# A change to a kernel

A Trainium2 kernel in raw Bass. Each change is traced through the code before it is run; then its result is given, and at the end why.

## The inputs

From the reference program:

~~~python
D_MODEL = 1024
BATCH = 1
SEQ = 256
DEPTH = 2
DEC_BATCH = 8
DEC_SEQ = 4
PAST_LEN = 2048
PAGE_SIZE = 128
N_MIXERS = 4
GROUP_W = D_MODEL // N_MIXERS
MIX_W = N_MIXERS * GROUP_W
HEAD_DIM = 64
N_HEADS = GROUP_W // HEAD_DIM
SSM_STATE = 64
SSM_GROUPS = 2
CONV_W = 4
D_FF = ((8 * D_MODEL // 3 + 127) // 128) * 128
CHUNK = 64
EPS = 1e-6
ROPE_BASE = 10000.0
RET_IN = 4 * GROUP_W
SSM_CONV_CH = GROUP_W + 2 * SSM_GROUPS * SSM_STATE
SSM_IN = GROUP_W + SSM_CONV_CH + N_HEADS
GDN_CONV_CH = 3 * GROUP_W
GDN_IN = GDN_CONV_CH + GROUP_W + 2 * N_HEADS
MLSTM_IN = 4 * GROUP_W + 2 * N_HEADS
IN_DIM = RET_IN + SSM_IN + GDN_IN + MLSTM_IN
kernel_name = "hymba_four_recurrent_group_decoder_step"
~~~

The reference program's inputs, by name, type and shape:

~~~text
x_prompt: float32 [1, 256, 1024]
x_sample: float32 [8, 4, 1024]
state_ret: float32 [2, 8, 4, 64, 64]
state_ssm: float32 [2, 8, 4, 64, 64]
state_ssm_conv: float32 [2, 8, 3, 512]
state_gdn: float32 [2, 8, 4, 64, 64]
state_gdn_conv: float32 [2, 8, 3, 768]
state_mlstm_C: float32 [2, 8, 4, 64, 64]
state_mlstm_n: float32 [2, 8, 4, 64]
state_mlstm_m: float32 [2, 8, 4]
w_in: float32 [2, 1024, 3860]
w_out: float32 [2, 1024, 1024]
norm_sandwich: float32 [2, 6, 1024]
ffn_w_gate: float32 [2, 2, 1024, 2816]
ffn_w_up: float32 [2, 2, 1024, 2816]
ffn_w_down: float32 [2, 2, 2816, 1024]
ret_norm: float32 [2, 256]
ssm_conv_w: float32 [2, 4, 512]
ssm_conv_b: float32 [2, 512]
ssm_dt_bias: float32 [2, 4]
ssm_A_log: float32 [2, 4]
ssm_D: float32 [2, 4]
ssm_norm: float32 [2, 256]
gdn_conv_w: float32 [2, 4, 768]
gdn_dt_bias: float32 [2, 4]
gdn_A_log: float32 [2, 4]
gdn_norm: float32 [2, 256]
mlstm_i_bias: float32 [2, 4]
mlstm_f_bias: float32 [2, 4]
mlstm_norm: float32 [2, 256]
~~~

## The kernel

This version passes the check below. Parts that the changes do not touch are left out, as marked.

~~~python
from contextlib import ExitStack
import numpy as np
import concourse.bass as bass
from concourse import mybir
F32 = mybir.dt.float32
F32R = mybir.dt.float32r
ALU = mybir.AluOpType
ACT = mybir.ActivationFunctionType
AX = mybir.AxisListType.X
P = 128
D = 1024
KT = D // P
SEQ = 256
# ... lines 14 to 17 left out
T = SEQ + NS
# ... lines 19 to 43 left out
NC = len(CONV_T)
# ... lines 45 to 47 left out
RING = 4
SLOT = KT * 256
DOWN = (8, 8, 6)
PAIRS = FT // 2
FFN_SLOTS = 2 * PAIRS + 4 * len(DOWN)
N_IN = len(BLOCKS)
POS_FFN = (0, FFN_SLOTS + N_IN + 4)
POS_IN = FFN_SLOTS
POS_OUT = POS_IN + N_IN
# ... lines 57 to 61 left out
Y_CREDIT = 4
FREE = 1
def constants():
# ... lines 65 to 107 left out
    pos = np.concatenate([np.arange(SEQ), PAST + np.arange(NS) % LS]).astype(np.float32)
# ... lines 109 to 126 left out
    c["ret_decs"] = np.broadcast_to(np.exp(LS * lg), (P, H))
# ... lines 128 to 146 left out
    sign = np.ones((P, 5, H))
# ... lines 148 to 195 left out
def trunk_kernel(nc, I, O):
    ctx = ExitStack()
    with ctx:
        named = {}
        def sb(name, shape):
            return ctx.enter_context(nc.sbuf_tensor(name, shape, F32))
# ... lines 202 to 204 left out
        def sem(name):
            if name not in named:
                named[name] = ctx.enter_context(nc.semaphore(name))
            return named[name]
# ... lines 209 to 213 left out
        y, yR = sb2("y", [P, KT, T])
        ring, ringR = sb2("ring", [P, RING, SLOT])
        rrow = sb("rrow", [P, T])
        lnr = sb("lnr", [P, T])
        ssum = sb("ssum", [P, T])
        sq = sb("sq", [P, 2, T])
        sg = sb("sg", [P, 2, T])
# ... lines 221 to 227 stand in the diff
        wg2 = sb("wg2", [P, DEPTH, KT, 20])
        wgf, wgfR = sb2("wg", [P, KT * 20 + P - 20])
        wghf = sb("wgh", [P, KT * 20 + P - 20])
        wg, wgR, wgh = (v[:, 0:KT * 20].rearrange("p (k n) -> p k n", k=KT) for v in (wgf, wgfR, wghf))
        gb2 = sb("gb2", [P, DEPTH, 20])
        al2 = sb("al2", [P, DEPTH, 12])
        sd2 = sb("sd2", [P, DEPTH, H])
        gbias = sb("gbias", [P, 20])
        alog = sb("alog", [P, 12])
        epsc = sb("epsc", [P, 1])
        gain_rows = rrow[0:96, 0:P]
# ... lines 239 to 264 left out
        last = sb("last", [P, NC, 27])
# ... lines 266 to 278 left out
        accB, accC, prodB = (er[:, :, :].rearrange("p a n -> p (a n)")[:, n * T:(n + 1) * T] for n in range(3))
# ... lines 280 to 284 left out
        aH, mH, urow = mrows[0:H, 0, :], mrows[0:H, 2, :], mrows[:, 1, :]
        r2row, r2rowR = sb2("r2row", [P, T])
        mL, mPv = rrow[0:H, :], lnr[0:H, :]
        mR = urow[0:H, :]
# ... lines 289 to 292 left out
        mm = sb("mm", [H, DEPTH, NB])
# ... lines 294 to 300 left out
        kb = sq
        ctmp = part(arena, NC * (3 + SEQ) + NC * NB * (3 + LS), NC, NB, LS)
        C4 = sg[:, :, :].rearrange("p a t -> p (a t)")[:, 0:NC * NS].rearrange("p (c b t) -> p c b t", c=NC, b=NB)
        Bb = Vg
        xtok_s = big[:, 0:11, :].rearrange("p k t -> p (k t)")[:, 0:3 * D].rearrange("p (c n) -> p c n", c=3)
# ... lines 306 to 316 left out
        at2 = ssum[:, 3 * HD:3 * HD + NS]
        tm2 = ssum[:, 3 * HD + NS:4 * HD]
        cols = sb("cols", [P, 10])
        tokm = part(ssum, HD, 2, HD)
# ... lines 321 to 333 left out
        VW2 = ssum[:, 0:HD]
# ... lines 335 to 339 left out
        ps = ctx.enter_context(nc.psum_tensor("ps", [P, 8, 512], F32))
# ... lines 341 to 343 left out
        ident, ones, bdones = C("ident"), C("ones"), C("bdones")
# ... lines 345 to 354 left out
        def head_sel(part_, h):
            return headR[part_, h:h + 1].broadcast_to([NS + H, P])
# ... lines 357 to 367 left out
        def bc(ap, dim, n):
            a = ap.unsqueeze(dim)
            s = list(a.shape)
            s[dim] = n
            return a.broadcast_to(s)
# ... lines 373 to 382 left out
        QT = {"gdn": 0, "ssd": 11, "ret": 14, "ml": 22}
        KTL = {"gdn": 2, "ssd": 10, "ret": 16, "ml": 24}
        VTL = {"gdn": 4, "ssd": 8, "ret": 18, "ml": 26}
        GATE = {"gdn": 6, "ssd": 12, "ret": 20, "ml": 28}
        DC = {"ssd": 0, "gdn": 4, "ml": 8}
        HW = {m: (HE if m == "ml" else HD) for m in MIX}
        NORM = {"ret": 0, "ssd": 2, "gdn": 4, "ml": 6}
        LOW = [VTL["ret"], VTL["ret"] + 1, VTL["ssd"], VTL["ssd"] + 1, VTL["gdn"], VTL["gdn"] + 1, QT["gdn"], QT["gdn"] + 1]
        def pair(ap, n0, n1):
            return ap[:, n0:n1, :].rearrange("p k t -> p (k t)")
# ... lines 393 to 399 stand in the diff
            return rows(gq if a == 0 else 1 - gq)
        def slot_of(m, b, a):
            return 2 * b + a if m == "ssd" else 2 * a + b
        def rows(b):
            return slice(b * HD, (b + 1) * HD)
        def toks(h):
            return slice(h * NS, (h + 1) * NS)
# ... lines 407 to 409 left out
        HEAD = (POS_FFN[0], POS_IN, POS_FFN[1])
        def high(pos):
            if pos == POS_OUT:
                return wout
            if POS_OUT < pos < POS_FFN[1]:
                return whighR[:, (pos - POS_OUT) % 2]
            return whead if pos in HEAD else whighR[:, pos % 2]
        w_in_s = [sem(f"weights_loaded_{s}") for s in range(RING)]
# ... lines 418 to 421 left out
        def added(l, post, m):
            return 1 + (l * 3 + post) * (KT - 1) + m
        def used(l, pos):
            for f in range(2):
                n = pos - POS_FFN[f]
                if 0 <= n < 2 * PAIRS:
                    return (up_used if n % 2 else gate_used)(l, f, n // 2)
                if 2 * PAIRS <= n < FFN_SLOTS:
                    mp, part = divmod(n - 2 * PAIRS, 3)
                    if part < 2:
                        return sem("down_part_done"), l * 16 + f * 8 + 2 * mp + part + 1
                    return sem("post_product_done"), l * 24 + 16 * f + 2 * mp + 2
            if pos < POS_OUT:
                return sem("proj_done"), l * NPT + 2 * (pos - POS_IN) + 2
            return sem("post_product_done"), l * 24 + 8 + 2 * (pos - POS_OUT) + 2
        def ring_pos(l, pos):
            s, i = pos % RING, pos // RING
            per = PER_SLOT - (1 if s == (POSITIONS - 1) % RING else 0)
            return s, (l * per + i + 1) * 16
# ... lines 441 to 443 left out
        def _(sp):
# ... lines 445 to 447 left out
            def load(l, pos, rows, src, free=None):
                if free is None:
                    if pos >= RING:
                        free = used(l, pos - RING)
                    elif l:
                        free = used(l - 1, POSITIONS - RING + pos if pos < RING - 1 else POSITIONS - RING - 1)
                    else:
                        free = sem("y_done"), Y_CREDIT
                hold(*free)
                s = pos % RING
                sp.dma_start(ring[:, s, 0:rows * 256].rearrange("p (k n) -> p k n", k=rows),
                             src).then_inc(w_in_s[s], 16)
            def ffn(l, f):
# ... lines 461 to 463 left out
                pos = POS_FFN[f]
# ... lines 465 to 479 left out
            def mixer_states(l):
                def store_samples(name, sx, done):
                    for b in range(NB):
                        sp.dma_start(O[name][bass.ds(l, 1), b].rearrange("o h d e -> d (o h) e"),
                                     sx[rows(b % 2), b // 2, :, 0:HD]).then_inc(done, 16)
# ... lines 485 to 509 left out
            for l in range(DEPTH):
# ... lines 511 to 515 left out
                for i in range(4):
                    load(l, POS_OUT + i, KT, wo[:, :, 256 * i:256 * i + 256])
# ... lines 518 to 524 left out
            ys = O["y_sample"].rearrange("b t d -> (b t) d")
            for c, (o, L) in enumerate(CH):
                sp.wait_ge(sem("x_out_read"), c + 1)
                sp.dma_start((yp[c] if c < 2 else ys)[:, 512:D], xtok_s[0:L, c, 512:D]).then_inc(sem("y_stored"), 16)
        @block.tensor
        def _(pe):
            def mm(out, lhsT, rhs, start=True, stop=True, **k):
                return pe.matmul(out, lhsT, rhs, start=start, stop=stop, **k)
            def tr(out, in_):
                return pe.transpose(out, in_, ident[0:in_.shape[0], 0:in_.shape[0]])
# ... lines 535 to 540 left out
            def first(l, tr, base, outs, dones):
                def cols(k, t):
                    return slice(k * 256 + t * P, k * 256 + t * P + P)
                def part(k):
                    for t in range(2):
                        mm(outs[0][t], high(base)[:, cols(k, t)], hdnR[:, k, :], k == 0, False)
                        mm(outs[0][t], ringR[:, base % RING][:, cols(k, t)], hdnR[:, k, :], False, False)
                def upper_part(k):
                    for t in range(2):
                        mm(outs[1][t], high(base + 1)[:, cols(k, t)], hdnR[:, k, :], k == 0, False)
                slot_ready(l, base)
                for k in range(KT):
                    hold(sem("hdn_high"), tr * 8 + k + 1)
                    part(k)
                    if k == 2:
                        hold(sem("weights_high"), l * N_POS + base + 2)
# ... lines 557 to 560 left out
                for half in range(2):
                    hold(sem("hdn_low"), tr * 2 + half + 1)
                    for t in range(2):
                        for k in range(4 * half, 4 * half + 4):
                            g = mm(outs[0][t], high(base)[:, cols(k, t)], yR[:, k, :], False, k == KT - 1)
                        if half:
                            g.then_inc(sem(dones[0]), 1)
                for t in range(2):
                    for k in range(KT):
                        mm(outs[1][t], high(base + 1)[:, cols(k, t)], yR[:, k, :], False, False)
# ... lines 571 to 575 left out
            def product(out, pos, t, rows, xh, xl, start=True, stop=True, order=range(KT)):
                wl, wh = ringR[:, pos % RING], high(pos)
# ... lines 578 to 597 left out
            def ffn(l, f):
                post = 2 * f
                tile = l * 44 + f * 22
                def pair(pos, tile0, j):
                    for n, done in enumerate(("gate_done", "up_done")):
                        slot_ready(l, pos + n, j)
                        for t in range(2):
                            hold(sem("h_done" if n else "silu_done"), tile0 + t + 1)
                            product(ps[:, 2 * t + n, 0:T], pos + n, t, KT, hdnR, yR)\
                                .then_inc(sem(done), 1)
                base = POS_FFN[f]
# ... lines 609 to 616 left out
                for mp in range(4):
                    for part, nk in enumerate(DOWN):
# ... lines 619 to 621 left out
                        ks = slice(8 * part, 8 * part + nk)
                        for t in range(2):
                            m = 2 * mp + t
                            if part == 0:
                                hold(sem("y_done"), l * 24 + post * 8 + m + 1)
                            d = product(ps[:, DOWN_BANK[m], 0:T], pos + 3 * mp + part, t, nk, bigR[:, ks], lowR[:, ks],
                                        part == 0, part == 2)
                            if part == 2:
# ... lines 630 to 654 stand in the diff
                marks[kind] = when(kind, l, *key)
                ins.then_inc(sem(kind), 1)
            def need(kind, l, *key):
                hold(sem(kind), when(kind, l, *key))
            def out_part(l, m, mixers):
                wl, wh = ringR[:, POS_OUT % RING], high(POS_OUT)
                bank = BANK1[m]
                for x_ in mixers:
                    need("mixed_ready", l, x_)
                    if x_ == "ret":
                        hold(sem("y_done"), l * 24 + 8 + m + 1)
# ... lines 666 to 671 left out
            def mixers(l):
# ... lines 673 to 691 left out
                def gates_back():
                    hold(sem("gates_copied"), l1)
                    for c, (o, L) in enumerate(CH):
                        g = tr(ps[0:L, 4, 20 * c:20 * c + 20], lnr[0:20, o:o + L])
                    g.then_inc(sem("gates_turned"), 1)
                def cumulated():
# ... lines 698 to 708 left out
                    mm(tb[:, 0, :], ones, G[:, 0, :])
                    mm(tb[:, 1, :], ones, G[:, 1, :])
                    mm(tb[:, 2, :], C("blk_s"), G[:, 2, :]).then_inc(sem("cum_done"), 1)
                def columns():
                    hold(sem("a_ready"), l1)
                    for h in range(H):
                        g = mm(ps[toks(h), 3, P:P + 8], ident[0:NS, 0:NS], pk[:, h, :])
                    g.then_inc(sem("cols_turned"), 1)
                def qk_norms():
# ... lines 718 to 720 left out
                    for n in range(4):
                        g = mm(ps[:, 4 + n, 0:T], bdones, (sg, sq)[n // 2][:, n % 2, :])
                    g.then_inc(sem("qk_norms_done"), 1)
                def beta_rows():
                    hold(sem("qk_norms_read"), l1)
                    hold(sem("beta_spread"), l1)
                    for a in range(2):
                        for c, (o, L) in enumerate(CH):
                            g = mm(ps[:, 6 + a, o:o + L],
                                   Bb[0:L, c, 2 * a:2 * a + 2, :].rearrange("p h d -> p (h d)"), ident[0:L, 0:L])
# ... lines 731 to 902 left out
                def dups(m, bank):
# ... lines 904 to 907 left out
                    for h in range(H):
                        b, a = (h // 2, h % 2) if m == "ssd" else (h % 2, h // 2)
                        src = qi[:, a, P:] if m == "ssd" else big[:, QT[m] + a, SEQ:T]
# ... lines 911 to 1234 left out
                slot_ready(l, POS_OUT)
# ... lines 1236 to 1248 left out
                for t in range(NC):
                    g = tr(ps[0:27, (4, 5, 7)[t // 4], (t % 4) * P:(t % 4 + 1) * P], last[:, t, :])
# ... lines 1251 to 1253 left out
            for l in range(DEPTH):
# ... lines 1255 to 1259 left out
                for i in range(1, 4):
                    slot_ready(l, POS_OUT + i)
                    for t in range(2):
                        m = 2 * i + t
                        hold(sem("y_done"), l * 24 + 8 + m + 1)
                        product(ps[:, BANK1[m % 4], 0:T], POS_OUT + i, t, KT, hdnR, bigR, order=LOW)\
# ... lines 1266 to 1270 left out
            pe.wait_ge(sem("y_done"), 24 * DEPTH + Y_CREDIT)
# ... lines 1272 to 1277 left out
        def _(act):
            A = act.activation
            n_chain = [0]
            def link(l, ins):
                n_chain[0] += 1
                ins.then_inc(sem("act_chain"), 1)
                act.wait_ge(sem("act_chain"), n_chain[0])
            act.sem_inc(sem("y_done"), Y_CREDIT)
# ... lines 1286 to 1294 left out
            def upper(l, pos, rows=KT, free=None, j=0):
                s, v = ring_pos(l, pos)
                act.wait_ge(w_in_s[s], v + j * 16)
                if free:
                    act.wait_ge(*free)
                A(high(pos)[:, 0:rows * 256], ring[:, s, 0:rows * 256], ACT.Copy)\
                    .then_inc(sem("weights_high"), 1)
            def next_upper(l, pos):
                if POS_OUT + 2 < pos < POS_FFN[1] + 2 and pos not in HEAD:
                    free = used(l, POS_OUT + 1 if pos < POS_FFN[1] else POS_OUT + 2)
                elif pos == POS_OUT + 2:
                    free = None
# ... lines 1307 to 1321 stand in the diff
                    A(y[:, k, :], x[:, k, :], ACT.Square).then_inc(sem("x_squared"), 1)
# ... lines 1323 to 1341 stand in the diff
                    n = l * 24 + post * 8 + m
                    act.wait_ge(sem("post_product_done"), n + 1)
                    if m >= 2:
                        act.wait_ge(sem("sums_added"), added(l, post, m) - 1)
                    src = ps[:, BANK1[m % 4] if post == 1 else DOWN_BANK[m], 0:T]
                    A(sq[:, m % 2, :], src, ACT.Square).then_inc(sem("squared"), 1)
                    A(y[:, m, :], src, ACT.Copy, scale=g).then_inc(sem("gained"), 1)
                    A(sg[:, m % 2, :], src, ACT.Square, scale=g).then_inc(sem("y_done"), 1)
            def ffn(l, f):
                base = POS_FFN[f]
                def silus(i0):
                    for t in range(2):
                        act.wait_ge(sem("gate_done"), i0 + t + 1)
                        act.wait_ge(sem("h_done"), i0 + t - 1 + H_CREDIT)
                        A(sg[:, t, :], ps[:, 2 * t, 0:T], ACT.Silu).then_inc(sem("silu_done"), 1)
# ... lines 1357 to 1368 left out
                for mp in range(4):
                    for part, rows in enumerate(DOWN):
                        n = 3 * mp + part
                        if n >= 2:
                            upper(l, pos + n, rows, used(l, pos + n - 2))
                    if mp:
                        products(l, 2 * f, (2 * mp - 2, 2 * mp - 1))
                if f == 0:
                    next_upper(l, POS_IN)
                elif l + 1 < DEPTH:
                    next_upper(l + 1, 0)
# ... lines 1380 to 1387 left out
            def mixers(l):
                l1 = l + 1
                def evacuate(i):
                    act.wait_ge(sem("proj_done"), l * NPT + i + 1)
                    src = ps[:, i if i < 4 else i % 2, 0:T]
                    if i in CONV_T:
                        ct = CONV_T.index(i)
                        A(big[:, i, 0:SEQ], src[:, 0:SEQ], ACT.Identity, bias=cbias[:, ct:ct + 1], scale=taps[:, ct, 3:4])
                        A(xP[:, ct, 3:], src[:, 0:SEQ], ACT.Copy)
                        g = A(xS[:, ct, :, 3:], src[:, SEQ:].rearrange("p (b t) -> p b t", t=LS), ACT.Copy)
                    elif i in (6, 7, 20, 21):
                        g = A(big[:, i, :], src, ACT.Silu)
                    elif i >= 28:
                        g = A(big[:, i, :], src, ACT.Tanh, scale=0.5)
                    elif i in (16, 17, 24, 25):
                        g = A(big[:, i, :], src, ACT.Copy, scale=HD ** -0.5)
                    else:
                        g = A(big[:, i, :], src, ACT.Copy)
                    g.then_inc(sem("proj_read"), 1)
                    if i % 2 and 1 < i < NPT - 3:
                        next_upper(l, POS_IN + (i + 3) // 2)
# ... lines 1409 to 1418 left out
                def qk_squares():
                    act.wait_ge(sem("conv_silu"), l * NC + 6)
                    act.wait_ge(sem("conv_s_silu"), l * 2 + 1)
                    A(sg[:, :, :], big[:, 0:2, :], ACT.Square)
                    A(sq[:, :, :], big[:, 2:4, :], ACT.Square).then_inc(sem("qk_squared"), 1)
                def gate_functions():
                    act.wait_ge(sem("u_ready"), l1)
                    link(l, A(AB[:, :, :], U[:, :, 0:12], ACT.Abs))
                    link(l, A(AB[:, :, :], AB[:, :, :], ACT.Exp, scale=-1.0))
                    A(AB[:, :, :], AB[:, :, :], ACT.Ln, bias=1.0)
                    A(alog[:, 0:8], alog[:, 0:8], ACT.Exp)
                    A(beta[:, :, :], U[:, :, 12:16], ACT.Exp).then_inc(sem("gate_exps"), 1)
                def qk_roots():
                    act.wait_ge(sem("qk_norms_done"), l1)
                    for n in range(4):
                        g = A((sg, sq)[n // 2][:, n % 2, :], ps[:, 4 + n, 0:T], ACT.Ln, bias=epsc[:, :])
                    link(l, g)
                    A(sg[:, :, :], sg[:, :, :], ACT.Exp, scale=-0.5)
                    A(sq[:, :, :], sq[:, :, :], ACT.Exp, scale=-0.5).then_inc(sem("qk_norms_read"), 1)
                def decay_exps(m, c, bank):
                    need("decay_rows", l, m, c)
                    act.wait_ge(sem("a_ready"), l1)
                    if m == "ml":
                        col = aT
                    else:
                        col = ncum[:, :, DC[m]:DC[m] + 4]
                    if c < 2:
                        for i in range(2):
                            for a in range(2):
                                h = slot_of(m, c, a)
                                g = A(DT[m][:, c, i, a, :], ps[:, bank, (2 * i + a) * P:(2 * i + a + 1) * P], ACT.Exp,
                                      bias=col[:, i, h:h + 1])
                    else:
                        act.wait_ge(sem("cols_ready"), l1)
                        g = A(DT2[m], ps[:, bank, 0:NS], ACT.Exp, bias=cols[:, COL[m]:COL[m] + 1])
                    mark(g, "decay_ready", l, m, c)
                def decay_factors():
                    act.wait_ge(sem("a_ready"), l1)
                    A(wexp[:, :, 0:8], wexp[:, :, 0:8], ACT.Exp).then_inc(sem("wexp_ready"), 1)
                    act.wait_ge(sem("erow_done"), l1)
                    for n in range(2):
                        A(er[:, 2 * n:2 * n + 2, :], B(5 + n, 2, 160), ACT.Exp)
                    A(decP[:, 0:4].rearrange("p (b n) -> p b n", b=2),
                      ps[:, 5:7, 0:320].rearrange("p b (n c) -> p b n c", n=2)[:, :, :, P - 1], ACT.Exp)
                    A(decS[:, 0:32], ps[:, 6, 320:352], ACT.Exp).then_inc(sem("er_read"), 1)
                def columns():
                    act.wait_ge(sem("cols_turned"), l1)
                    act.wait_ge(sem("a_ready"), l1)
                    link(l, A(cols[:, 0:8], ps[:, 3, P:P + 8], ACT.Copy))
                    A(cols[:, 3:5], cols[:, 3:5], ACT.Exp).then_inc(sem("cols_ready"), 1)
                def x_copies():
                    act.wait_ge(sem("x_turned_first"), l * 2 + 1)
                    A(XX[:, :, :, 0, :, :].rearrange("p a c b n -> p a c (b n)"),
                      ps[:, 2:4, 0:GW].rearrange("p a (c n) -> p a c n", c=2), ACT.Copy).then_inc(sem("x_copied"), 1)
                    act.wait_ge(sem("x_turned_first"), l * 2 + 2)
                    A(XX2[:, 0, :], ps[:, 7, NS:2 * NS], ACT.Copy).then_inc(sem("x_copied"), 1)
                def corner_copies():
                    act.wait_ge(sem("level_t"), level_count(l, 6))
                    for a in range(2):
                        s = solve_rows(1, a)
                        g = A(tmask[s, a, :, :, :].rearrange("p c b n -> p (c b n)"), ps[s, 2 + a, 0:GW], ACT.Copy)
# ... lines 1480 to 1553 left out
                def samples_decayed(pairs):
                    for bp in range(4)[pairs]:
                        for h in range(H):
                            v = SX["ml"][:, bp, h, :]
                            g = A(v, v, ACT.Copy, scale=decS[:, 48 + bp * H + h:49 + bp * H + h])
# ... lines 1559 to 1561 left out
                next_upper(l, POS_IN + 2)
# ... lines 1563 to 1605 left out
                A(m_splitR[0:H, 0:2, :], mrows[0:H, 0:2, :], ACT.Copy)
                A(m_splitR[0:H, 2, :], mH, ACT.Copy, scale=-1.0)
                A(eD[:, :], eD[:, :], ACT.Exp).then_inc(sem("m_rows_ready"), 1)
# ... lines 1609 to 1612 left out
                A(er[:, 4:6, :], B(5, 2, 160), ACT.Exp).then_inc(sem("m_tok_read"), 1)
# ... lines 1614 to 1621 left out
                A(wexp[:, 0:2, 8:12], wexp[:, 0:2, 8:12], ACT.Exp)
                A(cols[:, 8:9], cols[:, 8:9], ACT.Exp, scale=-1.0)
                A(cols[:, 5:6], cols[:, 5:6], ACT.Exp).then_inc(sem("ml_exps"), 1)
# ... lines 1625 to 1647 left out
                upper(l, POS_OUT)
# ... lines 1649 to 1655 left out
                upper(l, POS_OUT + 1)
# ... lines 1657 to 1661 left out
            for l in range(DEPTH):
# ... lines 1663 to 1667 left out
                for i in (2, 3):
                    next_upper(l, POS_OUT + i)
                    products(l, 1, (2 * i - 4, 2 * i - 3))
                products(l, 1, (4, 5))
                next_upper(l, POS_FFN[1])
                products(l, 1, (6, 7))
                between(l, 1, POS_FFN[1] + 1)
# ... lines 1675 to 1677 left out
            ys = O["y_sample"].rearrange("b t d -> (b t) d")
            yp = O["y_prompt"].rearrange("o (c p) d -> c p (o d)", p=P)
            for c, (o, L) in enumerate(CH):
                A(xtok_s[0:L, c, 0:512], ps[0:L, (0, 2, 5)[c], :], ACT.Copy).then_inc(sem("x_half_read"), 1)
            for c, (o, L) in enumerate(CH):
                act.wait_ge(sem("x_half_read"), c + 1)
                act.dma_start((yp[c] if c < 2 else ys)[:, 0:512], xtok_s[0:L, c, 0:512]).then_inc(sem("y_stored"), 16)
        @block.vector
        def _(dve):
            TT, TS, STT, CP = dve.tensor_tensor, dve.tensor_scalar, dve.scalar_tensor_tensor, dve.tensor_copy
            n_chain = [0]
            def link(l, ins):
                n_chain[0] += 1
                ins.then_inc(sem("dve_chain"), 1)
                dve.wait_ge(sem("dve_chain"), n_chain[0])
            dve.sem_inc(sem("h_done"), H_CREDIT)
            dve.memset(epsc[:, :], EPS)
            dve.memset(gb2[:, :, 12:16], 0.0)
            link(0, dve.memset(ssum[:, :], 0.0))
            for tile in (wghf[:, KT * 20:].bitcast(F32R), wgfR[:, KT * 20:]):
                CP(tile, ssum[:, 0:P - 20])
            dve.memset(U[:, :, :], 0.0)
            dve.memset(Vm[:, :, :, HD:], 1.0)
            dve.memset(pk[:, :, :], 0.0)
            dve.memset(cbias[:, 0:6], 0.0)
            link(0, dve.memset(al2[:, :, 8:12], -1.0))
            dve.sem_inc(sem("sums_added"), 1)
            for k in range(KT + 1):
                if k < KT:
                    dve.wait_ge(sem("x_turned"), k + 1)
                    CP(x[:, k, :], ps[:, k, 0:T]).then_inc(sem("x_done"), 1)
                if k > 1:
                    dve.wait_ge(sem("x_squared"), k)
                    g = TT(ssum[:, :], y[:, 0, :] if k == 2 else ssum[:, :], y[:, k - 1, :], ALU.add)
# ... lines 1712 to 1716 left out
            CP(gn[:, :, :, :].rearrange("p l i k -> p (l i k)"), B(0, 96))
            dve.wait_ge(sem("params_turned"), 2)
            link(0, CP(p2[:, :, :].rearrange("p l n -> p (l n)"), B(1, 104)))
            dve.wait_ge(sem("x_done"), KT)
            def upper(out, in_):
                return CP(out, in_)
            def lower(out, in_, high):
                return TT(out, in_, high, ALU.subtract)
            def lower_weights(l, pos, rows=KT, j=0):
                dve.wait_ge(sem("weights_high"), l * N_POS + pos + 1 + j * 4)
# ... lines 1727 to 1733 stand in the diff
                    ks = slice(4 * n, 4 * n + 4)
                    dve.wait_ge(sem("hdn_high"), tr * 8 + 4 * n + 4)
                    lower(yR[:, ks, :], y[:, ks, :], hdn[:, ks, :]).then_inc(sem("hdn_low"), 1)
# ... lines 1737 to 1744 stand in the diff
                lower_weights(0, 1)
            def add_squares(l, p, m):
                n, s = l * 24 + 8 * p + m, added(l, p, m)
                if m < KT - 1:
                    dve.wait_ge(sem("squared"), n + 1)
                    if m == 0:
                        g = CP(ssum[:, :], sq[:, 0, :])
                    else:
                        dve.wait_ge(sem("squares_added"), s)
                        g = TT(ssum[:, :], ssum[:, :], sq[:, m % 2, :], ALU.add)
# ... lines 1755 to 1758 left out
                TT(accB if m == 0 else prodB, y[:, m, :], x[:, m, :], ALU.mult).then_inc(sem("crossed"), 1)
                if m == KT - 1:
                    return
                dve.wait_ge(sem("y_done"), n + 1 + Y_CREDIT)
                if m == 0:
                    CP(accC, sg[:, 0, :]).then_inc(sem("sums_added"), 1)
                else:
                    dve.wait_ge(sem("sums_added"), s)
                    TT(accC, accC, sg[:, m % 2, :], ALU.add)
                    dve.wait_ge(sem("crossed"), n + 1)
                    TT(accB, accB, prodB, ALU.add).then_inc(sem("sums_added"), 1)
# ... lines 1770 to 1790 stand in the diff
                if not last:
                    low_halves(tr + 1)
                    lower_weights((tr + 1) // 3, after)
            def layer_parameters(l):
                l1 = l + 1
                dve.wait_ge(sem("gate_params_loaded"), 16 * 26)
                CP(gbias[:, :], gb2[:, bass.ds(l, 1), :].rearrange("p o n -> p (o n)"))
# ... lines 1798 to 1800 left out
                if l == 0:
                    dve.wait_ge(sem("late_const_loaded"), 16)
                    for n, r in (("ident", identR), ("neg", negR), ("neg4", neg4R)):
# ... lines 1804 to 1811 left out
            def ffn(l, f):
                base = POS_FFN[f]
                def hidden(i, tile, t):
# ... lines 1815 to 1818 left out
                    TT(h, sg[:, t, :], ps[:, 2 * t + 1, 0:T], ALU.mult).then_inc(sem("h_product"), 1)
# ... lines 1820 to 1862 left out
            def mixers(l):
# ... lines 1864 to 1869 left out
                def conv(ct):
# ... lines 1871 to 1873 left out
                    for j in (0, 1, 2):
                        g = STT(out, xP[:, ct, j:j + SEQ], taps[:, ct, j:j + 1], out, ALU.mult, ALU.add)
# ... lines 1876 to 1879 left out
                def sample_conv(n):
# ... lines 1881 to 1883 left out
                    bcw = lambda j: taps[:, c0:c1, j:j + 1].unsqueeze(3).broadcast_to([P, c1 - c0, NB, LS])
# ... lines 1885 to 1888 left out
                    for j in (1, 2, 3):
                        link(l, TT(cs, xS[:, c0:c1, :, j:j + LS], bcw(j), ALU.mult))
                        link(l, TT(ct, ct, cs, ALU.add))
                    TT(ct, ct, cbias[:, c0:c1].unsqueeze(2).unsqueeze(3).broadcast_to([P, c1 - c0, NB, LS]), ALU.add)\
                        .then_inc(sem("conv_s_done"), 1)
                    CP(last[:, c0:c1, 0:3], xP[:, c0:c1, SEQ:SEQ + 3])
                    CP(last[:, c0:c1, 3:27].rearrange("p c (b j) -> p c b j", j=3), xS[:, c0:c1, :, LS:LS + 3])\
                        .then_inc(sem("last_ready"), 1)
                def gate_logits():
                    dve.wait_ge(sem("gates_turned"), l1)
                    TT(U[:, 0:2, :], B(4, 2, 20), bc(gbias[:, :], 1, 2), ALU.add)
                    link(l, TT(U[0:NS, 2, :], ps[0:NS, 4, 40:60], gbias[0:NS, :], ALU.add))
                    TT(U[:, :, :], U[:, :, :], bc(sign, 1, 3), ALU.mult).then_inc(sem("u_ready"), 1)
                def gate_decays():
                    dve.wait_ge(sem("gate_exps"), l1)
                    link(l, STT(SP[:, :, :], U[:, :, 0:12], 0.0, AB[:, :, :], ALU.max, ALU.add))
                    TS(alog[:, 0:8], alog[:, 0:8], -1.0, None, ALU.mult)
                    link(l, TS(beta[:, :, :], beta[:, :, :], 1.0, None, ALU.add))
                    link(l, dve.reciprocal(beta[:, :, :], beta[:, :, :]))
                    TT(G[:, :, :], SP[:, :, :], bc(alog[:, :], 1, 3), ALU.mult).then_inc(sem("decays_ready"), 1)
                    CP(Bb[:, :, :, :], bc(beta[:, :, :], 3, HD)).then_inc(sem("beta_spread"), 1)
                def cumulated():
# ... lines 1911 to 1917 left out
                    link(l, TT(cum[:, 1, 8:12], cum[:, 1, 8:12], ps[:, 3, 72:76], ALU.add))
# ... lines 1919 to 1927 left out
                def qk_normed():
                    dve.wait_ge(sem("qk_norms_read"), l1)
                    STT(big[:, 0:2, :], big[:, 0:2, :], HD ** -0.5, sg[:, :, :], ALU.mult, ALU.mult)
                    link(l, TT(big[:, 2:4, :], big[:, 2:4, :], sq[:, :, :], ALU.mult))
                    dve.wait_ge(sem("beta_rows_done"), l1)
                    TT(kb[:, :, :], big[:, 2:4, :], ps[:, 6:8, 0:T], ALU.mult).then_inc(sem("kb_ready"), 1)
                def spread_decays():
                    TT(Gx[:, 0:16].rearrange("p (a h) -> p a h", h=H), bc(G[0:NS, 2, 4:8], 1, 4),
                       bc(C("obp", NS), 2, H), ALU.mult)
                    TT(Gx[:, 16:48].rearrange("p (a h) -> p a h", h=H), bc(G[0:NS, 2, 0:4], 1, NB),
                       bc(C("onehot", NS), 2, H), ALU.mult).then_inc(sem("decays_spread"), 1)
                def triangle():
# ... lines 1940 to 1958 left out
                    TT(XX2[:, 1, :], XX2[:, 1, :], C("id32"), ALU.add).then_inc(sem("xt_first"), 1)
                def mask(k):
                    dve.wait_ge(sem("level_t"), level_count(l, k))
                    TT(tmask[:, :, :, :, :].rearrange("p a c b n -> p a (c b) n"), ps[:, 2:4, 0:GW].rearrange("p a (n d) -> p a n d", n=4),
                       bc(bc(level[:, k, :], 1, 4), 1, 2), ALU.mult).then_inc(sem("t_masked"), 1)
# ... lines 1964 to 1973 left out
                def rotate_sine():
                    dve.wait_ge(sem("rotated"), l1)
                    TT(sine3, ps[:, 4:7, 0:T], bc(C("sin"), 1, 3), ALU.mult)
                    TT(lnr[:, :], ps[:, 7, 0:T], C("sin"), ALU.mult).then_inc(sem("rotated_read"), 1)
                def rotate():
# ... lines 1979 to 1982 left out
                    TT(rq[:, 3, :], rq[:, 3, :], lnr[:, :], ALU.add).then_inc(sem("ret_turned"), 1)
# ... lines 1984 to 1997 left out
                def m_lows():
                    dve.wait_ge(sem("m_rows_ready"), l1)
                    TT(m_splitR[NS:NS + H, 0:2, :], mrows[0:H, 0:2, :], m_splitR[0:H, 0:2, :].bitcast(F32), ALU.subtract)
                    STT(m_splitR[NS:NS + H, 2, :], mH, -1.0, m_splitR[0:H, 2, :].bitcast(F32), ALU.mult, ALU.subtract).then_inc(sem("m_rows_arg"), 1)
                def m_tokens(bank):
# ... lines 2003 to 2012 left out
                    TT(Gx[:, 48:64].rearrange("p (a h) -> p a h", h=H), bc(sml[0:NS, 3, 0:H], 1, 4),
                       bc(C("first", NS), 2, H), ALU.mult).then_inc(sem("ml_decay_spread"), 1)
# ... lines 2015 to 2166 left out
                CP(lnr[0:20, :], ps[0:20, 5, 0:T]).then_inc(sem("gates_copied"), 1)
# ... lines 2168 to 2220 left out
                TT(qi[:, :, :], bc(big[:, QT["ssd"], P:T], 1, 2), er[:, 0:2, :], ALU.mult).then_inc(sem("qi_ready"), 1)
# ... lines 2222 to 2312 left out
            for c, (o, L) in enumerate(CH):
                CP(xtok_s[0:L, c, 512:D], ps[0:L, (1, 3, 6)[c], :]).then_inc(sem("x_out_read"), 1)
# ... lines 2315 to 2459 left out
~~~

## The check

Each version is built for the chip and then run in the instruction-level simulator with its race detector on. The run must end, and the outputs must be finite and agree with the reference within bounds. A version can fail by a data race, a semaphore race, a deadlock, NaN or inf, wrong values, a read of memory that it has not written, or a refusal by the build. The simulator fills memory that was never written with NaN and refuses most reads of bytes that still belong to an earlier tile.

## Change 1, to the kernel above

~~~diff
--- before.py
+++ after.py
@@ -221,7 +221,8 @@
         gn = sb("gn", [P, DEPTH, 6, KT])
         p2 = sb("p2", [P, DEPTH, 52])
         gpost = sb("gpost", [P, DEPTH, 3, KT])
-        s0 = sb("s0", [P, T])
+        NQ = T // 3
+        s0, rcol, r2col, ucol, lncol = (sb(n, [NQ, 3]) for n in ("s0", "rcol", "r2col", "ucol", "lncol"))
         pcol = sb("pcol", [P, 52])
         taps = sb("taps", [P, NC, 4])
         cbias = sb("cbias", [P, NC])
@@ -393,7 +394,7 @@
         RAW = {m: big[:, VTL[m]:VTL[m] + 2, :] for m in MIX}
         SQ = {"gdn": sq[:, :, :], "ret": big[:, 16:18, :], "ssd": big[:, 10:12, :], "ml": big[:, 24:26, :]}
         RN = {"gdn": sg[:, :, :], "ret": big[:, 14:16, :], "ml": big[:, 6:8, :]}
-        BANK1 = (2, 0, 3, 6)
+        BANK1 = (2, 0, 3, 1)
         DOWN_BANK = (4, 5, 2, 3, 0, 1, 2, 3)
         DOWN_H = (8, 16, FT)
         def solve_rows(gq, a):
@@ -630,25 +631,41 @@
                                 d.then_inc(sem("post_product_done"), 1)
                         if part < 2:
                             d.then_inc(sem("down_part_done"), 1)
+            def columns_sum(bank, rows_, start, stop):
+                for c in range(3):
+                    g = mm(ps[0:NQ, bank, c:c + 1], rows_[:, c * NQ:(c + 1) * NQ], ones[:, 0:1], start, stop)
+                return g
+            def spread(bank, col):
+                for c in range(3):
+                    g = mm(ps[:, bank, c * NQ:(c + 1) * NQ], col[:, c:c + 1].broadcast_to([NQ, P]), ident[0:NQ, 0:NQ])
+                return g
             def norm_sums(l, post):
                 s, n = added(l, post, KT - 1), l * 24 + post * 8 + KT
+                tr = l * 3 + post
                 more = l * 3 + post < 3 * DEPTH - 1
                 pe.wait_ge(sem("squares_added"), s)
-                mm(ps[:, 4, 0:T], ones, ssum[:, :], True, False)
+                columns_sum(4, ssum, True, False)
                 if more:
                     pe.wait_ge(sem("sums_added"), s)
-                    mm(ps[:, 7, 0:T], ones, accC, True, False)
-                    mm(ps[:, 5, 0:T], ones, accB, True, False)
+                    columns_sum(7, accC, True, False)
+                    columns_sum(5, accB, True, False)
                 pe.wait_ge(sem("squared"), n)
-                mm(ps[:, 4, 0:T], ones, sq[:, 1, :], False, True).then_inc(sem("norm_sum"), 1)
+                columns_sum(4, sq[:, 1, :], False, True).then_inc(sem("norm_sum"), 1)
                 if more:
+                    pe.wait_ge(sem("y_done"), n + Y_CREDIT)
+                    columns_sum(7, sg[:, 1, :], False, True)
                     pe.wait_ge(sem("crossed"), n)
-                    mm(ps[:, 5, 0:T], ones, prodB, False, True)
-                    pe.wait_ge(sem("y_done"), n + Y_CREDIT)
-                    mm(ps[:, 7, 0:T], ones, sg[:, 1, :], False, True).then_inc(sem("cross_sum"), 1)
+                    columns_sum(5, prodB, False, True).then_inc(sem("cross_sum"), 1)
+                pe.wait_ge(sem("roots_ready"), 2 * tr + 2)
+                spread(6 if more else 7, rcol).then_inc(sem("roots_spread"), 1)
+                if more:
+                    pe.wait_ge(sem("roots_ready"), 2 * tr + 3)
+                    spread(5, r2col).then_inc(sem("roots_spread"), 1)
             def norm_first():
                 pe.wait_ge(sem("squares_added"), 1)
-                mm(ps[:, 4, 0:T], ones, ssum[:, :]).then_inc(sem("norm_sum"), 1)
+                columns_sum(4, ssum, True, True).then_inc(sem("norm_sum"), 1)
+                pe.wait_ge(sem("roots_ready"), 1)
+                spread(5, r2col).then_inc(sem("roots_spread"), 1)
             marks = {}
             def mark(ins, kind, l, *key):
                 assert when(kind, l, *key) == marks.get(kind, 0) + 1, (kind, key)
@@ -1307,15 +1324,24 @@
                 else:
                     free = used(l, pos - 2) if pos >= 2 and pos not in HEAD and pos - 2 not in HEAD else None
                 upper(l, pos, free=free)
-            def upper_hdn(tr):
-                for k in range(KT):
+            def upper_quarter(l, pos, n):
+                s, v = ring_pos(l, pos)
+                if n == 0:
+                    act.wait_ge(w_in_s[s], v)
+                    if pos - 2 not in HEAD and pos >= 2:
+                        act.wait_ge(*used(l, POS_OUT + 2 if pos == POS_FFN[1] + 1 else pos - 2))
+                g = A(high(pos)[:, n * 512:(n + 1) * 512], ring[:, s, n * 512:(n + 1) * 512], ACT.Copy)
+                if n == 3:
+                    g.then_inc(sem("weights_high"), 1)
+            def upper_hdn(tr, ks=range(KT)):
+                for k in ks:
                     act.wait_ge(sem("hdn_full"), tr * 8 + k + 1)
                     A(hdn[:, k, :].bitcast(F32R), y[:, k, :], ACT.Copy).then_inc(sem("hdn_high"), 1)
             def logs():
                 act.preload_act_table_set("natural_log_exp_and_others")
             def root(l, src, out, done):
-                link(l, A(lnr[:, :], src, ACT.Ln, bias=epsc[:, :], scale=1.0 / D))
-                A(out, lnr[:, :], ACT.Exp, scale=-0.5).then_inc(sem(done), 1)
+                link(l, A(lncol[:, :], src, ACT.Ln, bias=epsc[0:NQ, :], scale=1.0 / D))
+                A(out, lncol[:, :], ACT.Exp, scale=-0.5).then_inc(sem(done), 1)
             def norm_first():
                 for k in range(KT):
                     act.wait_ge(sem("x_done"), k + 1)
@@ -1323,19 +1349,23 @@
                 next_upper(0, 0)
                 logs()
                 act.wait_ge(sem("norm_sum"), 1)
-                root(0, ps[:, 4, 0:T], r2row[:, :], "r2_ready")
+                root(0, ps[0:NQ, 4, 0:3], r2col[:, :], "roots_ready")
                 next_upper(0, 1)
                 upper_hdn(0)
             def between(l, post, after):
                 tr = 3 * l + post
                 act.wait_ge(sem("norm_sum"), tr + 2)
-                root(l, ps[:, 4, 0:T], rrow[:, :], "rrow_ready")
+                root(l, ps[0:NQ, 4, 0:3], rcol[:, :], "roots_ready")
                 if tr == 3 * DEPTH - 1:
                     return
-                next_upper((tr + 1) // 3, after)
+                upper_quarter((tr + 1) // 3, after, 0)
                 act.wait_ge(sem("sum_ready"), tr + 1)
-                root(l, s0[:, :], r2row[:, :], "r2_ready")
-                upper_hdn(tr + 1)
+                root(l, s0[:, :], r2col[:, :], "roots_ready")
+                upper_quarter((tr + 1) // 3, after, 1)
+                upper_quarter((tr + 1) // 3, after, 2)
+                upper_hdn(tr + 1, (0,))
+                upper_quarter((tr + 1) // 3, after, 3)
+                upper_hdn(tr + 1, range(1, KT))
             def products(l, post, ms):
                 for m in ms:
                     g = gpost[:, l, post, m:m + 1]
@@ -1727,7 +1757,7 @@
                 n = rows * 256
                 lower(ringR[:, pos % RING, 0:n], ring[:, pos % RING, 0:n], high(pos)[:, 0:n].bitcast(F32)).then_inc(sem("weights_split"), 1)
             def normed(tr, i, k):
-                STT(y[:, k, :], x[:, k, :], gn[:, i // 6, i % 6, k:k + 1], r2row[:, :], ALU.mult, ALU.mult)\
+                STT(y[:, k, :], x[:, k, :], gn[:, i // 6, i % 6, k:k + 1], ps[:, 5, 0:T], ALU.mult, ALU.mult)\
                     .then_inc(sem("hdn_full"), 1)
             def low_halves(tr):
                 for n in range(2):
@@ -1737,8 +1767,8 @@
             def norm_first():
                 lower_weights(0, 0)
                 dve.wait_ge(sem("norm_sum"), 1)
-                dve.wait_ge(sem("r2_ready"), 1)
-                CP(s0[:, :], ps[:, 4, 0:T])
+                CP(s0[:, :], ps[0:NQ, 4, 0:3])
+                dve.wait_ge(sem("roots_spread"), 1)
                 for k in range(KT):
                     normed(0, 0, k)
                 low_halves(0)
@@ -1770,21 +1800,23 @@
             def between(l, p, after):
                 tr = 3 * l + p
                 last = tr == 3 * DEPTH - 1
-                dve.wait_ge(sem("rrow_ready"), tr + 1)
                 if not last:
+                    dve.wait_ge(sem("roots_ready"), 2 * tr + 2)
                     dve.wait_ge(sem("cross_sum"), tr + 1)
-                    link(l, TT(urow[:, :], ps[:, 7, 0:T], rrow[:, :], ALU.mult))
-                    link(l, STT(urow[:, :], ps[:, 5, 0:T], 2.0, urow[:, :], ALU.mult, ALU.add))
-                    link(l, TT(urow[:, :], urow[:, :], rrow[:, :], ALU.mult))
-                    TT(s0[:, :], s0[:, :], urow[:, :], ALU.add).then_inc(sem("sum_ready"), 1)
+                    link(l, TT(ucol[:, :], ps[0:NQ, 7, 0:3], rcol[:, :], ALU.mult))
+                    link(l, STT(ucol[:, :], ps[0:NQ, 5, 0:3], 2.0, ucol[:, :], ALU.mult, ALU.add))
+                    link(l, TT(ucol[:, :], ucol[:, :], rcol[:, :], ALU.mult))
+                    TT(s0[:, :], s0[:, :], ucol[:, :], ALU.add).then_inc(sem("sum_ready"), 1)
+                dve.wait_ge(sem("roots_spread"), 2 * tr + 2)
+                root_row = ps[:, 7 if last else 6, 0:T]
                 for ks in ((k,) for k in range(KT)) if last else ((0,), (1,), (2, 3), (4, 5), (6, 7)):
                     n = len(ks)
                     ys, xs = (v[:, ks[0]:ks[0] + n, :] for v in (y, x))
-                    link(l, TT(ys, ys, bc(rrow[:, :], 1, n), ALU.mult))
+                    link(l, TT(ys, ys, bc(root_row, 1, n), ALU.mult))
                     TT(xs, xs, ys, ALU.add).then_inc(sem("x_done"), n)
                     if not last:
                         if ks[0] == 0:
-                            dve.wait_ge(sem("r2_ready"), tr + 2)
+                            dve.wait_ge(sem("roots_spread"), 2 * tr + 3)
                         dve.wait_ge(sem("x_done"), KT * (tr + 1) + ks[-1] + 1)
                         for k in ks:
                             normed(tr + 1, 6 * l + 2 * p + 2, k)
~~~

### Trace

1. The diff, hunk by hunk.
 - `s0` shrinks from [P, T] to [NQ, 3]; `rcol`, `r2col`, `ucol`, `lncol` are new.
 - `BANK1` changes bank 6 to bank 1 for m%4 = 3.
 - PE: `columns_sum` and `spread` are new; `norm_sums` and `norm_first` use them on banks 4, 5, 7, and spread roots into banks 5, 6 or 7. Semaphores: `roots_ready`, `roots_spread`.
 - ACT: `upper_quarter` is new; `upper_hdn` takes `ks`; `root` uses `lncol`; `between` and `norm_first` read [96, 3] from bank 4.
 - DVE: `normed` reads bank 5; `norm_first` copies [96, 3]; `between` works on columns and multiplies by a bank 6 or 7 row.

2. Shapes. The 8 sample batches of 4 tokens give NS = 32, so T = 288, NQ = 96, and 3·96 = 288 covers every token. `columns_sum` uses a [128, 96] stationary and a [128, 1] moving operand, giving [96, 1] in column c: token c·96+p sits at (p, c). `spread` uses `col[:, c:c+1].broadcast_to([NQ, P])` as stationary and `ident[0:NQ, 0:NQ]` as moving: out[m, n] = col[n, c]. That returns token c·96+n to every partition. The mapping is consistent. `head_sel` already builds a broadcast stationary.

3. Semaphore counts. `roots_ready`: `norm_first` gives 1, `between` at tr gives 2tr+2 and then 2tr+3. PE waits 1, 2tr+2, 2tr+3. `roots_spread`: 1, then 2tr+2, 2tr+3; DVE waits match. At tr = 0: 2, 3; tr = 2: 6, 7; tr = 5: 12 only, on both sides. Each count has one incrementing engine. Counts agree.

4. Is there a circular wait? PE spreads the first root after ACT's first `root`, which needs only `norm_sum`. ACT's second root needs `sum_ready`, which DVE gives after `roots_ready` 2tr+2 and `cross_sum`; PE gives `cross_sum` before waiting for any root. `upper_quarter(.., 0)` waits for its slot load and for a use of pos-2 (or POS_OUT+2), whose products PE issued earlier. No cycle appears in the printed lines.

5. Bank 5: does `spread(5, r2col)` overwrite the cross sum while DVE reads it? DVE reads `ps[0:NQ, 5, 0:3]` before the `s0` add that increments `sum_ready`, and each intermediate goes through `link`. ACT waits for `sum_ready` before giving `roots_ready` 2tr+3. The spread is therefore ordered after the read.

6. Banks 6 and 7. Bank 6 is no longer in `BANK1`, and `DOWN_BANK` uses banks 0 to 5, so the products leave it free. DVE reads root rows before `hdn_full` reaches its last count, and `first` needs `hdn_high` for all eight tiles before moving on. Bank 7 takes the spread only when `last`, where no cross sum uses it. Mixer writers of banks 1 and 6 are partly left out.

7. Bank 1 for m = 3 and 7: PE holds `y_done` at l·24+8+m+1, which with `Y_CREDIT` 4 means that ACT finished tile m-4. Before the next FFN, `norm_sums` waits for `y_done` at n + Y_CREDIT, so m = 7 has been read. Bank 1's preceding mixer use is left out.

8. DVE operands. `normed` has x in SBUF and one PSUM tensor; `TT(ys, ys, bc(root_row...))` has one PSUM tensor; `ucol` with bank 7 or 5 likewise. The Trainium skill's PSUM page allows at most one PSUM tensor input, so these are legal.

9. `upper_quarter`: four slices of 512 make 2048 = KT·256, and only n = 3 increments `weights_high`. For pos = POS_FFN[1]+1 the free condition is POS_OUT+2, as in `next_upper`; for POS_IN+1 it is pos-2; for pos 1 there is none. ACT is a strict FIFO queue, and its quarters are issued in order before the marked one. This matches the replaced call.

10. Accumulation in bank 4. The lines are `columns_sum(4, ssum, True, False)`, then `columns_sum(4, sq[:, 1, :], False, True)`. Inside, the loop passes the same `start` to c = 0, 1 and 2. Do three open groups survive in one bank? The PSUM page of the Trainium skill says that a first matmul clears the written bits of the whole 2 KiB bank over the quadrants it writes, and a later non-first matmul overwrites where the bit is clear. By hand, for partitions 0 to 95 (three quadrants):
 - c = 0, start: bits cleared, column 0 written, bit 0 set.
 - c = 1, start: all bits cleared, bit 0 included; column 1 written, bit 1 set.
 - c = 2, start: bits 0 and 1 clear; column 2 written, bit 2 set.
 - Second call, c = 0, no start: bit 0 clear, so column 0 becomes the `sq[:, 1, :]` sum alone.
 - c = 1: the same loss. c = 2: bit 2 set, so it adds properly.

 Nothing between the calls restores the bits, since the two other calls go to banks 7 and 5.

11. The same happens in bank 7 (`accC`, then `sg[:, 1, :]`) and bank 5 (`accB`, then `prodB`). `norm_first` escapes, because each of its columns is complete in one matmul.

12. Size of the error. For tokens 0 to 191 the sum of squares contains only tile m = 7, one of eight. Ln with scale 1/D then sees about an eighth of the mean, so `rcol` is about 2.8 times too large. It multiplies every y before the residual add, in all six post-norms. `s0` also gets about an eighth of its cross terms, which makes `r2col` wrong. Only tokens 192 to 287 are right. The error reaches the whole prompt output up to token 191.

13. Does it turn into NaN? Bank 4 stays a positive sum of squares, so its Ln is finite. `s0` adds r²·C (positive) and 2r·B over 128 channels, which is small against 1024-channel sums; a negative value would need an unusually strong anticorrelation. Finite results are more likely.

14. Ranking. The lost partial sums are certain on every schedule. The orderings traced close, with left-out mixer lines the only remainder. The forecast is that the run ends with finite outputs far from the reference.

Verdict before the run: it gives wrong values (chance of passing: 3 in 100).

### Result

The version failed with a data race.

~~~text
PsumBankConflict: PSUM bank conflict (core 0): DVE READ(ps) and the earlier Activation READ(ps) both use PSUM bank 4, partitions 0-31, and nothing orders them: the earlier instruction is Activation instruction #15 and engine DVE is only synchronized with Activation instructions through #14.
Prior Instruction I-9277 : ACT Activation wait:S[norm_sum]>=1 out=[dt.float32@lncol_set:[[3, 96], [1, 3]]] in=[dt.float32@ps_set+2048:[[4096, 96], [1, 3]], dt.float32@epsc_set:[[1, 96], [1, 1]], 0.0009765625, 0] func=ActivationFunctionType.Ln  update:S[act_chain]++1
Current Instruction I-10914 : DVE TensorCopy wait:S[norm_sum]>=1 out=[dt.float32@s0_set:[[3, 96], [1, 3]]] in=[dt.float32@ps_set+2048:[[4096, 96], [1, 3]]] 
~~~

## Trying a fix

The message names two unordered readers of bank 4, partitions 0-31. Activation #15 is the `Ln` in `root` inside `norm_first`; the DVE TensorCopy is `CP(s0[:, :], ps[0:NQ, 4, 0:3])`. Both wait for `norm_sum` >= 1, which does not order one after the other; DVE is synchronized only through #14. The change replaced the wait for `r2_ready`, which stood before the copy, with one for `roots_spread` placed after it. A wait for `roots_ready` >= 1 before the copy supplies the order, since the chained `Exp` gives it after `Ln`; it keeps the copy beside the spread. Steps 10 and 11 found a second fault, still hidden: interleaved open column groups lose sums in banks 4, 7 and 5. Each column has to be completed by both matmuls before the next column's start clears the bits.

~~~diff
--- before.py
+++ after.py
@@ -632,7 +632,9 @@
                         if part < 2:
                             d.then_inc(sem("down_part_done"), 1)
-            def columns_sum(bank, rows_, start, stop):
+            def columns_sum(bank, *parts):
                 for c in range(3):
-                    g = mm(ps[0:NQ, bank, c:c + 1], rows_[:, c * NQ:(c + 1) * NQ], ones[:, 0:1], start, stop)
+                    for i, v in enumerate(parts):
+                        g = mm(ps[0:NQ, bank, c:c + 1], v[:, c * NQ:(c + 1) * NQ], ones[:, 0:1],
+                               i == 0, i == len(parts) - 1)
                 return g
             def spread(bank, col):
@@ -645,16 +647,12 @@
                 more = l * 3 + post < 3 * DEPTH - 1
                 pe.wait_ge(sem("squares_added"), s)
-                columns_sum(4, ssum, True, False)
+                pe.wait_ge(sem("squared"), n)
+                columns_sum(4, ssum, sq[:, 1, :]).then_inc(sem("norm_sum"), 1)
                 if more:
                     pe.wait_ge(sem("sums_added"), s)
-                    columns_sum(7, accC, True, False)
-                    columns_sum(5, accB, True, False)
-                pe.wait_ge(sem("squared"), n)
-                columns_sum(4, sq[:, 1, :], False, True).then_inc(sem("norm_sum"), 1)
-                if more:
                     pe.wait_ge(sem("y_done"), n + Y_CREDIT)
-                    columns_sum(7, sg[:, 1, :], False, True)
+                    columns_sum(7, accC, sg[:, 1, :])
                     pe.wait_ge(sem("crossed"), n)
-                    columns_sum(5, prodB, False, True).then_inc(sem("cross_sum"), 1)
+                    columns_sum(5, accB, prodB).then_inc(sem("cross_sum"), 1)
                 pe.wait_ge(sem("roots_ready"), 2 * tr + 2)
                 spread(6 if more else 7, rcol).then_inc(sem("roots_spread"), 1)
@@ -664,5 +662,5 @@
             def norm_first():
                 pe.wait_ge(sem("squares_added"), 1)
-                columns_sum(4, ssum, True, True).then_inc(sem("norm_sum"), 1)
+                columns_sum(4, ssum).then_inc(sem("norm_sum"), 1)
                 pe.wait_ge(sem("roots_ready"), 1)
                 spread(5, r2col).then_inc(sem("roots_spread"), 1)
@@ -1768,4 +1766,5 @@
                 lower_weights(0, 0)
                 dve.wait_ge(sem("norm_sum"), 1)
+                dve.wait_ge(sem("roots_ready"), 1)
                 CP(s0[:, :], ps[0:NQ, 4, 0:3])
                 dve.wait_ge(sem("roots_spread"), 1)
~~~

`roots_ready` reaches 1 only after Activation has read bank 4, and its later increments come from the same queue. Every column group now closes before another starts, so no partial sum is lost. The moved waits depend on Activation and DVE work that precedes the PE results, so no cycle appears. The main remaining risk is bank 1 or bank 6 in the left-out mixer lines, or a left-out wait for an old root semaphore. A pass is more likely than not. Chance of passing: 72 in 100.

The patched version passed the check.

The pass confirms that the added wait removes the reported conflict, and it cures that fault; the patched version was not run on a chip. No run tested the column regrouping alone, so the loss of sums is not proven by one. The regrouping gives up the early matmuls on `ssum`, `accC` and `accB`, which now follow the waits for the last tile. Completing each column first is one cure, not the only one: the columns are disjoint, so on a chip `start` on the first column's first matmul alone would also keep the sums, since the other columns would find their bits clear and overwrite. Moving the copy behind the `roots_spread` wait would also order it.

## Why change 1 failed

The Trainium skill's PSUM page gives the rule: two engines on one bank and 32-partition quadrant at the same time collide, two reads included. It reports a raised `PSUM_COLLISION`, status 1004 and mostly wrong data for colliding reads. A chip would be harmed where the reads overlap. Before the change, `dve.wait_ge(sem("r2_ready"), 1)` protected the copy: that count came from the `Exp` after the linked `Ln`.

The trace in hindsight. No step traced the DVE side of `norm_first`. Step 3 matched semaphore totals for it and step 5 tested read order only for bank 5. The removed `dve.wait_ge(sem("r2_ready"), 1)` was never listed with what it guarded, and equal counts were taken as order. Step 14's "with left-out mixer lines the only remainder" is therefore false, and so is its forecast that the run ends with finite outputs.

Steps 10 and 11 name a second fault that the PSUM page supports: each `start` clears the written bits of the bank over the quadrants written. The message does not report it; the race lies earlier, in `norm_first`. The patched version lacks it, because `columns_sum` completes each column before the next one starts.

Step 12's "Only tokens 192 to 287 are right" holds for the sums only. Recurrent mixers likely carry earlier errors into later tokens. Its "about an eighth of its cross terms" for `s0` leaves out the factor `rcol`: by its own estimate r² is about eight times too large, so the r²·C part comes out near its usual size and the 2r·B part at about a third.

To carry over. When a change moves a PSUM read ahead of a wait or replaces that wait, list every other engine that reads or writes the same bank and quadrant, and what orders it against that read, since by the PSUM page two reads at the same time collide too.
